# A change to a kernel

A Trainium2 kernel in raw Bass. Each change is traced through the code before it is run; then its result is given, and at the end why.

## The inputs

From the reference program:

~~~python
D_MODEL = 1024
BATCH = 1
SEQ = 256
DEPTH = 2
GRID_W = 64
CTX_LEN = 256
ROPE_THETA = 10000.0
NORM_EPS = 1e-6
SUBLN_EPS = 1e-5
LN_EPS = 1e-5
Q_BLOCK = 128
A_GROUPS = 8
A_WIDTH = D_MODEL // 2
A_GROUP_DIM = A_WIDTH // A_GROUPS
A_CHUNK = 128
B_HEADS = 4
B_HEAD_DIM = 64
B_V_DIM = 2 * B_HEAD_DIM
B_WIDTH = B_HEADS * B_V_DIM
B_QK = B_HEADS * 2 * B_HEAD_DIM
EVEN_IN = 3 * A_WIDTH + 2 * B_QK + 2 * B_WIDTH
EVEN_MIX = A_WIDTH + B_WIDTH
EVEN_SPLITS = (A_WIDTH, 2 * A_WIDTH, 3 * A_WIDTH, 3 * A_WIDTH + B_QK,
               3 * A_WIDTH + 2 * B_QK, 3 * A_WIDTH + 2 * B_QK + B_WIDTH)
C_HEADS = 8
C_NOPE = 128
C_ROPE = 64
C_V = 128
C_Q_RANK = 256
C_KV_RANK = 128
C_WIDTH = C_HEADS * C_V
ODD_IN = C_Q_RANK + C_KV_RANK + C_ROPE + C_WIDTH
ODD_SPLITS = (C_Q_RANK, C_Q_RANK + C_KV_RANK, C_Q_RANK + C_KV_RANK + C_ROPE)
N_EVEN = (DEPTH + 1) // 2
N_ODD = DEPTH // 2
F32 = jnp.float32
HEAD_DIM = 64
HEADS_A = 8
HEADS_B = 8
HEADS_C = 8
WIDTH = HEADS_A * HEAD_DIM
def setup_inputs(seed=0):
    out = dict(first_inputs(seed))
    for name, value in second_inputs(seed + 1).items():
        if name != "x":
            out[name + "_2"] = value
    return out
def setup_inputs(seed=0):
    import zlib
    import numpy as np
    out = dict(_drawn_inputs(seed))
    spreads = {}
    factors = {'norm_w': 8.0,
     'ada_b': 5.768,
     'a_bs': 8.0,
     'a_ln_w': 8.0,
     'a_ln_b': 8.0,
     'b_lq1': 8.0,
     'b_lk1': 4.053,
     'b_lq2': 189.136,
     'b_lk2': 8.0,
     'b_subln_w': 8.0,
     'c_q_norm_w': 8.0,
     'c_wq_b': 2.697,
     'c_kv_norm_w': 8.0,
     'final_w': 2.702,
     'norm_gain_2': 4.118,
     'forget_bias_2': 2.866}
    for name, (base, spread) in spreads.items():
        noise = np.random.default_rng([zlib.crc32(name.encode()), seed]).standard_normal(out[name].shape)
        drawn = base * np.exp(spread * noise) if base else spread * noise
        out[name] = __import__('jax').numpy.asarray(drawn.astype(out[name].dtype))
    for name, factor in factors.items():
        out[name] = (out[name] * factor).astype(out[name].dtype)
    return out
~~~

## The kernel

This version passes the check below. Parts that the changes do not touch are left out, as marked.

~~~python
from contextlib import ExitStack
import numpy as np
import concourse.bass as bass
import concourse.mybir as mybir
F32 = mybir.dt.float32
F32R = mybir.dt.float32r
I32 = mybir.dt.int32
ALU = mybir.AluOpType
ACT = mybir.ActivationFunctionType
AX_X = mybir.AxisListType.X
P = 128
D = 1024
KT = D // P
SEQ = 256
TOK = 512
LAT, CTX = slice(0, SEQ), slice(SEQ, TOK)
NORMED, EARLY = (LAT, CTX), (CTX, LAT)
GRID_W = 64
NORM_EPS = 1e-6
# ... lines 20 to 23 left out
C_HEADS, C_NOPE, C_ROPE, C_V = 8, 128, 64, 128
C_Q_RANK, C_KV_RANK = 256, 128
C_QH = C_NOPE + C_ROPE
MLA_SCALE = float(C_QH) ** -0.5
QK_SCALE = 0.125
# ... lines 29 to 39 left out
NRAW, NSPLIT, NBANK = 4, 3, 3
WEL = 1024
V_C, V_CCTX, V_NORM, V_ADAB, V_FINAL, V_GAIN2, V_SUBLN, V_QN, V_KVN, V_END = (
    0, 8, 16, 32, 80, 88, 104, 105, 107, 108)
K_AXC, K_AXS, K_PRC, K_PRS, K_ID, K_MASK, K_CUM, K_END = 0, 256, 512, 768, 1024, 1152, 1408, 1664
# ... lines 45 to 49 left out
    half = B_HEAD_DIM // 2
# ... lines 51 to 70 left out
def block1_chunks():
# ... lines 72 to 75 left out
    l1 = [("cq", 0), ("cq", 1), ("cz", 0), ("cz", 1), ("cz", 2), ("cz", 3), ("ckv", 0), ("kr", 0),
          ("wq", 0), ("wkv", 0), ("wq", 1), ("wkv", 1), ("wq", 2), ("wq", 3)]
    l1 += [("cz", m) for m in range(4, 8)] + [("oout", m) for m in range(KT)]
# ... lines 79 to 88 left out
    for half in range(2):
# ... lines 90 to 92 left out
                out += [("g", NTRIP - 4 + m) for m in range(4)]
    return out + [("out", m) for m in range(KT)]
def chunk_groups(name, i):
# ... lines 96 to 106 stand in the diff
        return []
    if name == "merge":
        return [("merge", (i[0], i[1], n), "act") for n in range(2)]
    if name == "branch":
        return [("y", (i[0], i[1], n), "dve") for n in range(2)]
# ... lines 112 to 118 stand in the diff
L0_CHUNKS, L1_CHUNKS = block1_chunks()
B2_CHUNKS = block2_chunks()
C0, C1, C2 = len(L0_CHUNKS), len(L1_CHUNKS), len(B2_CHUNKS)
B1_CHUNKS = L0_CHUNKS + L1_CHUNKS
CB = C0 + C1
# ... lines 124 to 138 left out
G1_OF = {(k, i): g for g, (k, i, e, c) in enumerate(G1)}
# ... lines 140 to 164 left out
L1_PAIR = {10 + p: p for p in range(NPAIR1)}
# ... lines 166 to 175 left out
MIX_ORDER = [i for s in sorted(L0_SPLITS) for i in L0_SPLITS[s]]
L1_FREE = L1_CHUNKS.index(("wq", 0))
WKV_SLOT = [L1_CHUNKS.index(("wkv", i)) for i in range(2)]
# ... lines 179 to 184 left out
LAT_SLOT = L1_CHUNKS.index(("kr", 0))
# ... lines 186 to 275 left out
        b, half, j = i
# ... lines 277 to 287 left out
        b, half, j = i
# ... lines 289 to 304 left out
def build_program(nc, t, out):
    with ExitStack() as ctx:
# ... lines 307 to 310 left out
        def sem(name):
            return ctx.enter_context(nc.semaphore(name))
# ... lines 313 to 323 left out
        vec = sb("vec", [P, V_END])
# ... lines 325 to 329 left out
        expd = sb("expd", [P, 2, TOK])
# ... lines 331 to 335 left out
        ntmp = sb("ntmp", [P, 4, SEQ])
        rs_v = ntmp[:, 0:2, :].rearrange("p a n -> p (a n)")
        rs_t = terms2[:, :, :].rearrange("p a n -> p (a n)")
        rs = sb("rs", [P, TOK])
        col = sb("col", [P, 4, 4])
        gain2_0 = sb("gain2_0", [P, KT])
        small = sb("small", [P, 64])
# ... lines 343 to 345 left out
        ident = const[:, K_ID:K_ID + P]
# ... lines 347 to 360 left out
        ws_t = expd[:, :, :].rearrange("p a (g q) -> p (a g) q", q=P)
        kr_o = work[:, 0:512]
        qn_o = work[:, 512:2560].rearrange("p (h n) -> p h n", h=C_HEADS)
        qr_o = work[:, 2560:3584].rearrange("p (h n) -> p h n", h=4)
        kn_o = work[:, 3584:7680].rearrange("p (h n) -> p h n", h=C_HEADS)
# ... lines 366 to 372 stand in the diff
        NQK = 4
        q_h = work[:, 0:1024].rearrange("p (r n) -> p r n", r=NQK)
        k_h = work[:, 1024:2048].rearrange("p (r n) -> p r n", r=NQK)
# ... lines 376 to 380 left out
        y_tmp = ntmp[:, :, :].rearrange("p (n a) c -> p n (a c)", n=2)
# ... lines 382 to 384 left out
        soft = [neg_s[:, 0, :], neg_s[:, 1, :], expd[:, 0, 0:384], expd[:, 1, 0:384]]
# ... lines 386 to 409 left out
        pj, sc, tr, ac = ps("pj", [P, NBANK, 512]), ps("sc", [P, 2, 512]), ps("tr", [P, 2, 512]), ps("ac", [P, 512])
# ... lines 411 to 415 left out
        ones_set, eps_set, lam_set = sem("ones_set"), sem("eps_set"), sem("lam_set")
# ... lines 417 to 424 left out
        freed = {"act": sem("freed_act"), "dve": sem("freed_dve")}
# ... lines 426 to 432 left out
        act_step, dve_step = sem("act_step"), sem("dve_step")
# ... lines 434 to 436 left out
        sc_mix, sc_mixed = sem("sc_mix"), sem("sc_mixed")
        pr_set, m_hi_set, m_lo_set = sem("pr_set"), sem("m_hi_set"), sem("m_lo_set")
        sc_done, max_set, exp_set, prob_set = sem("sc_done"), sem("max_set"), sem("exp_set"), sem("prob_set")
# ... lines 440 to 448 stand in the diff
        ctx_sums, ctx_rows = ac[:, 2:4], sc[:, 1, CTX]
        q_sums, kv_sums = ac[:, 8:10], ac[:, 16:20]
        q_stat, kv_stat = lnst[:, 0:3, 0:2], lnst[:, 0:3, 4:8]
# ... lines 452 to 464 left out
        def bank(g):
            return pj[:, g % NBANK, :]
        def value_bank(name, n):
            return (bank(n) if name == "av" else (sc[:, 0, :], sc[:, 1, :], ac[:, :])[n]) if n < 3 else tr[:, 1, :]
        def layer_gain(lay, k):
            c = V_GAIN2 + KT * lay + k
            return vec[:, c:c + 1] if lay else gain2_0[:, k:k + 1]
# ... lines 472 to 515 left out
        def group_bank_free(eng, g, lay):
# ... lines 517 to 519 left out
            if g >= NBANK:
                who = groups[g - NBANK][2]
                base = 0 if lay is None else FREED1[who] + lay * FREED2[who]
                eng.wait_ge(freed[who], base + free[g - NBANK])
        def proj_ready(eng, g, lay):
            eng.wait_ge(proj_done, (g if lay is None else GB + lay * NG2 + g) + 1)
        def freed_at(g, lay):
            groups, free = (G1, FREE1) if lay is None else (G2, FREE2)
            who = groups[g][2]
            return freed[who], (0 if lay is None else FREED1[who] + lay * FREED2[who]) + free[g]
# ... lines 530 to 575 left out
        def _(sp):
# ... lines 577 to 580 left out
            def load_raw(r):
# ... lines 582 to 584 left out
                dst = raw[:, r % NRAW, 0:flat_len(r)].rearrange("p (k m) -> p k m", k=src.shape[1])
# ... lines 586 to 639 left out
        def _(act):
            steps = [0]
            def after(ins):
                steps[0] += 1
                ins.then_inc(act_step, 1)
                act.wait_ge(act_step, steps[0])
# ... lines 646 to 700 left out
            def value_evacuate(name, n):
                act.wait_ge(value_done, 4 * VALUE_NAMES.index(name) + n + 1)
                dst = (vt_e if name == "av" else v_e)[:, n, :]
# ... lines 704 to 724 left out
            def l0_turned(use):
# ... lines 726 to 734 left out
                else:
# ... lines 736 to 739 left out
                    nc.scalar.activation(expd[:, i % 2, :], src, ACT.Copy, scale=subln).then_inc(tr_free, 1)
            def rope_input(i, dst_scale, src):
                if i >= 2:
                    act.wait_ge(rope_out, i - 1)
                nc.scalar.activation(rope[:, i % 2, :], src, ACT.Copy, scale=dst_scale).then_inc(rope_in, 1)
            def l0_evacuate(c):
# ... lines 746 to 753 left out
                if kind == "au":
                    nc.scalar.activation(gate_e[:, i, :], src, ACT.Gelu).then_inc(freed["act"], 1)
                elif kind in ("bq", "bk"):
                    n = 2 * i + (kind == "bk")
                    scale = QK_SCALE if kind == "bq" else 1.0
                    dst = q_e if kind == "bq" else k_e
                    rope_input(n, scale, src[:, LAT])
                    nc.scalar.activation(dst[:, i, CTX], src[:, CTX], ACT.Copy, scale=scale).then_inc(freed["act"], 1)
                else:
                    n = i + 4 * (kind == "az")
                    if n >= 2:
                        prev = L0_CHUNKS[c - 2]
                        act.wait_ge(*freed_at(G1_OF[prev], None))
                    nc.scalar.activation(tanh[:, n % 2, :], src, ACT.Tanh, scale=0.5).then_inc(tanh_set, 1)
            def l0_exp(u):
                keys = unit_cols(u)
                nk = keys.stop - keys.start
                for a in range(2):
                    n = 2 * u + a
                    act.wait_ge(max_set, 2 * u + 4 if u % 4 == 2 else n + 1)
                    if u >= 1:
                        act.wait_ge(prob_set, u)
                    nc.scalar.activation(expd[:, a, 0:nk], sc[:, a, keys], ACT.Exp, bias=small[:, n % 8:n % 8 + 1],
                                         accum_out=small[:, 8 + n % 8:9 + n % 8]).then_inc(exp_set, 1)
            def product_hi(i):
                n = MIX_ORDER.index(i)
                act.wait_ge(pr_set, n + 1)
                nc.scalar.activation(m_hi[:, TOK * i:TOK * i + TOK], prod_e[:, n % NMIX, :], ACT.Copy).then_inc(m_hi_set, 1)
            n_turn = TR1_OF[("ws", 0)]
            for s in range(L0_IN + L0_DRAIN):
# ... lines 784 to 786 left out
                for u in L0_UNITS.get(s - 2, []):
                    act.wait_ge(pv_done, slot_units(L0_UNITS, u)[-1] + 1)
                    nc.scalar.activation(o_e[:, u // 4, P * (u % 4):P * (u % 4) + P], ac[:, P * (u % 4):P * (u % 4) + P],
                                         ACT.Copy).then_inc(o_set, 1)
# ... lines 791 to 805 left out
                if s == LN_RSTD:
                    act.wait_ge(ln_stat, 4)
                    after(nc.scalar.activation(lnst[:, :, 0], lnst[:, :, 7], ACT.Ln, bias=eps_ln[:, 0:1]))
                    nc.scalar.activation(lnst[:, :, 1], lnst[:, :, 0], ACT.Exp, scale=-0.5).then_inc(ln_rstd, 1)
# ... lines 810 to 816 left out
                if s == LAM_SLOT:
                    act.wait_ge(lam_set, 2)
                    nc.scalar.activation(small[:, 34:36], small[:, 32:34], ACT.Exp).then_inc(lam_exp, 1)
# ... lines 820 to 824 left out
            for m in range(KT + 1):
                if m >= 1:
                    cols = slice(0, TOK) if m <= HALVED else LAT
                    act.wait_ge(*freed_at(G1_OF[("eout", m - 1)], None))
# ... lines 829 to 836 left out
            split_hi(C0)
            context_square(HALVED)
            split_hi(C0 + 1)
            context_square(HALVED + 1)
            act.wait_ge(amod_set, 10)
            def l1_norm_hi(v0, v1):
                for v in range(v0, v1):
                    k, half = norm_tile(1, v)
                    norm_hi(2 * KT + v, k, (LAT, CTX)[half], mod[:, 1, k, half:half + 1])
            l1_norm_hi(0, KT - 2)
            split_hi(C0 + 2)
# ... lines 848 to 852 left out
                act.wait_ge(pv_done, 16 + i // 2)
                turned(use, prob_t[:, i % 2, :], src)
            def l1_evacuate(c):
# ... lines 856 to 871 stand in the diff
                    elif kind == "cz":
# ... lines 873 to 880 stand in the diff
                        j = 9 + i
                        act.wait_ge(rope_out, j - 1)
                        nc.scalar.activation(rope[:, j % 2, :], src[:, 0:SEQ], ACT.Copy, scale=MLA_SCALE)\
                            .then_inc(freed["act"], 1)
            for s in range(L1_IN + L1_DRAIN):
                if 1 <= s < L1_FREE:
                    split_hi(C0 + s + AHEAD)
# ... lines 888 to 890 left out
                p = L1_PAIR.get(s - 3)
                if p is not None:
                    heads, q = slice(p // 2 * 2, p // 2 * 2 + 2), slice(P * (p % 2), P * (p % 2) + P)
                    act.wait_ge(pr_set, 8 + p + 1)
# ... lines 895 to 908 stand in the diff
                    l1_turned(n_turn)
                    n_turn += 1
                if L1_FREE <= s < L1_IN:
                    for c in late_splits(s):
                        split_hi(C0 + c + AHEAD)
                if s in L1_PAIR:
                    for u in (2 * L1_PAIR[s], 2 * L1_PAIR[s] + 1):
# ... lines 916 to 923 stand in the diff
                if m >= 1:
                    act.wait_ge(*freed_at(G1_OF[("oout", m - 1)], None))
                    early_h_hi(0, m - 1)
                    square(2, m - 1, x_t[:, m - 1, LAT], SEQ)
                    nc.scalar.activation(scr[:, (m - 1) % 2, SEQ:TOK], x_t[:, m - 1, LAT], ACT.Square,
                                         scale=vec[:, V_FINAL + m - 1:V_FINAL + m]).then_inc(sq_done, 1)
                if m == MISC_M:
                    misc_split_hi(0)
            for lay in range(LAYERS_2):
                def h_evacuate(c):
                    for kind, i, _ in chunk_groups(*B2_CHUNKS[c]):
                        g = G2_OF[(kind, i)]
                        src = bank(g)[:, 0:SEQ]
                        if kind in ("y", "out"):
                            continue
                        proj_ready(act, g, lay)
                        if kind == "qi":
                            nc.scalar.activation(qi_h[:, i, :], src, ACT.Copy).then_inc(freed["act"], 1)
                        elif kind in ("q", "k"):
                            scale = QK_SCALE if kind == "q" else 1.0
                            if BRANCH_ORDER[i // 4] == FORGET:
                                dst = q_h if kind == "q" else k_h
                                nc.scalar.activation(dst[:, i % NQK, :], src, ACT.Copy, scale=scale).then_inc(freed["act"], 1)
                            else:
                                h_rope_input(rope_free(i), kind == "k", scale, src)
                        elif kind == "v":
# ... lines 950 to 952 left out
                            nc.scalar.activation(v_h[:, n, :], bank(g), ACT.Copy).then_inc(freed["act"], 1)
                        elif kind == "g":
                            if i >= 2:
                                act.wait_ge(*freed_at(G2_OF[("g", i - 2)], lay))
                            if i < 2:
                                act.wait_ge(is_acc, lay * 16 + (12 if i == 0 else 16))
                            nc.scalar.activation(tanh[:, i % 2, 0:SEQ], src, ACT.Tanh, scale=0.5).then_inc(tanh_set, 1)
                        elif kind == "merge":
                            b, half, n = i
                            q = 3 * half + b
                            if q >= 2:
                                act.wait_ge(*freed_at(G2_OF[("y", ((q - 2) % 3, (q - 2) // 3, n))], lay))
                            nc.scalar.activation(gate_h[:, gate_slot(b, half, n), :], bank(g), ACT.Tanh, scale=0.5)\
                                .then_inc(freed["act"], 1)
                def h_rope_input(n, place, scale, src):
                    act.wait_ge(rope_out, ROPES1 + lay * ROPES2 + n)
                    nc.scalar.activation(rope[:, int(place), :], src, ACT.Copy, scale=scale).then_inc(freed["act"], 1)
                def h_turned(use):
# ... lines 971 to 977 left out
                    elif kind == "mt":
# ... lines 979 to 982 left out
                        nc.scalar.activation(hi, tiles, ACT.Copy, scale=0.5).then_inc(tr_free, 1)
# ... lines 984 to 990 left out
                nc.scalar.activation(misc_sb, ac[few_rows, 0:SEQ], ACT.Copy).then_inc(misc_set, 1)
                nc.scalar.activation(ki_h[0:HEAD_DIM, :], ac[0:HEAD_DIM, 0:SEQ], ACT.Copy)
                nc.scalar.activation(ki_h[HEAD_DIM:P, :], ac[0:HEAD_DIM, 0:SEQ], ACT.Copy).then_inc(misc_set, 1)
                n_turn2 = 0
                for s in range(B2_IN + B2_DRAIN):
                    if lay == LAST and s - 1 in RESIDUAL_SLOT:
                        n = RESIDUAL_SLOT[s - 1]
                        act.wait_ge(x_turned, n + 1)
                        nc.scalar.activation(y_tok[:, n % 2, y_cols(n // 2)], sc[:, n % 2, :], ACT.Copy).then_inc(x_copied, 1)
# ... lines 1000 to 1007 left out
                    if s >= 2 and s - 2 < C2 and s <= B2_IN + 1 and B2_CHUNKS[s - 2][0] == "g":
                        i = B2_CHUNKS[s - 2][1]
                        act.wait_ge(og_set, lay * NTRIP + i + 1)
                        nc.scalar.activation(g_hi[:, i, :], ntmp[:, 2 * (i % 2) + 1, :], ACT.Copy).then_inc(g_hi_set, 1)
# ... lines 1012 to 1025 left out
                    if s in IDX_SLOT:
                        m = IDX_SLOT[s]
                        act.wait_ge(is_done, lay * (HEADS // 2) + m + 1)
                        if m == 3:
                            act.wait_ge(*freed_at(G2_OF[("g", 0)], lay))
                        for n in (2 * m, 2 * m + 1):
                            if n >= 2:
                                act.wait_ge(is_acc, lay * 16 + 2 * (n - 1))
                            nc.scalar.activation(relu[:, n % 2, :], sc[:, n % 2, 0:384], ACT.Relu).then_inc(is_relu, 1)
# ... lines 1035 to 1058 left out
            def last_square(half, n):
                act.wait_ge(*freed_at(y_group(half, n), LAST))
                nc.scalar.activation(scr[:, n, :], y_tok[:, n, y_cols(half)], ACT.Square,
                                     accum_out=y_squares[:, 2 * half + n:2 * half + n + 1]).then_inc(y_sq, 1)
# ... lines 1063 to 1082 left out
        def _(dve):
            steps = [0]
            def after(ins):
                steps[0] += 1
                ins.then_inc(dve_step, 1)
                dve.wait_ge(dve_step, steps[0])
# ... lines 1089 to 1237 left out
            def l0_evacuate(c):
# ... lines 1239 to 1246 left out
                elif kind == "az":
                    dst = product_place(i)
# ... lines 1249 to 1252 left out
            def l0_max(u):
                if u % 4 == 3:
                    return
                for a in range(2):
                    n = 2 * u + a
                    if u % 4 == 2:
                        dve.wait_ge(sc_done, n + 3)
                        two = small[:, 4:8].rearrange("p (e a) -> p a e", a=2)
                        nc.vector.tensor_reduce(two[:, a, :], sc[:, a, :].rearrange("p (e k) -> p e k", e=2), AX_X, ALU.max,
                                                negate=True).then_inc(max_set, 2)
# ... lines 1263 to 1266 left out
            def l0_normalise(u):
# ... lines 1268 to 1274 left out
                dst = prob[:, u % 2, 0:nk]
# ... lines 1276 to 1360 left out
            dve.wait_ge(*freed_at(G1_OF[("adat", 19)], None))
            modulation(1, 0, KT, 10)
            for m in range(KT + 1):
                if m >= 1:
# ... lines 1365 to 1371 left out
                    last.then_inc(freed["dve"], 1)
# ... lines 1373 to 1408 left out
            split_lo(C0 + 2)
            context_residual(HALVED + 2)
            def latent_rsqrt(stat, sums, count, done):
                dve.wait_ge(lat_mm, done)
                after(nc.vector.tensor_scalar(stat[:, 0, :], sums, 1.0 / count, NORM_EPS, ALU.mult, ALU.add))
                column_rsqrt(stat[:, 2, :], stat[:, 0, :], stat[:, 1, :]).then_inc(lat_col, 1)
# ... lines 1415 to 1418 left out
            def l1_evacuate(c):
                for kind, i, _ in chunk_groups(*L1_CHUNKS[c]):
                    g = G1_OF[(kind, i)]
                    if kind == "kr":
                        dve.wait_ge(rope_in, 9)
                        rotate(rope[:, 0, :], kr_o[:, LAT], ax_cos, ax_sin, AX_SHUFFLE)
                    elif kind == "qr":
                        dve.wait_ge(*freed_at(g, None))
# ... lines 1427 to 1449 stand in the diff
                    latent_rsqrt(q_stat, q_sums, C_Q_RANK, 1)
                if 1 <= s < L1_FREE:
                    split_lo(C0 + s + AHEAD)
                if s == 3:
# ... lines 1454 to 1467 stand in the diff
                    dve.wait_ge(m_hi_set, 8 + p + 1)
                    nc.vector.tensor_tensor(mix_o[1][:, heads, q], prod_o[:, :, q], mix_o[0][:, heads, q].bitcast(F32),
# ... lines 1470 to 1483 stand in the diff
                    heads, q = slice(p // 2 * 2, p // 2 * 2 + 2), slice(P * (p % 2), P * (p % 2) + P)
                    dve.wait_ge(pv_done, 16 + p + 1)
                    nc.vector.scalar_tensor_tensor(
                        prod_o[:, :, q], ac[:, SEQ * (p % 2):SEQ * (p % 2) + SEQ].rearrange("p (e n) -> p e n", e=2), 0.5,
                        x_t[:, heads, SEQ + P * (p % 2):SEQ + P * (p % 2) + P], ALU.mult, ALU.mult).then_inc(pr_set, 1)
                if s in L1_PAIR:
                    for u in (2 * L1_PAIR[s], 2 * L1_PAIR[s] + 1):
                        j = (32 + u) % 8
                        dve.wait_ge(exp_set, 32 + u + 1)
                        if u >= 2:
                            dve.wait_ge(tr_done, TR1_OF[("p1", u - 2)] + 1)
                        after(nc.vector.reciprocal(small[:, 16 + j:17 + j], small[:, 8 + j:9 + j]))
                        nc.vector.tensor_scalar(prob[:, u % 2, :], expd[:, u % 2, :], small[:, 16 + j:17 + j], None, ALU.mult)\
                            .then_inc(prob_set, 1)
                if L1_FREE <= s <= L1_IN:
                    for c in late_splits(s):
                        split_lo(C0 + c + AHEAD)
            nc.vector.tensor_tensor(gain2_0[:], vec[:, V_FINAL:V_FINAL + KT], vec[:, V_GAIN2:V_GAIN2 + KT], ALU.mult)\
                .then_inc(gain_set, 1)
            dve.wait_ge(gain_set, 1)
            for m in range(KT + 1):
                if m >= 1:
                    g = G1_OF[("oout", m - 1)]
                    proj_ready(dve, g, None)
                    nc.vector.scalar_tensor_tensor(x_t[:, m - 1, LAT], bank(g)[:, LAT], mod[:, 1, 2 * KT + m - 1, 0:1],
                                                   x_t[:, m - 1, LAT], ALU.mult, ALU.add).then_inc(freed["dve"], 1)
# ... lines 1510 to 1520 left out
            for lay in range(LAYERS_2):
                masks = (mask[:, P:SEQ], mask)
                def h_evacuate(c):
                    for kind, i, _ in chunk_groups(*B2_CHUNKS[c]):
                        g = G2_OF[(kind, i)]
                        if kind == "k" and BRANCH_ORDER[i // 4] != FORGET:
                            dve.wait_ge(*freed_at(g, lay))
                            rotate_two(rope[:, :, :], qk_h[:, i % NQK, :, :], pr_cos, pr_sin, PR_SHUFFLE)
                        elif kind == "g":
# ... lines 1530 to 1532 left out
                            nc.vector.scalar_tensor_tensor(a, tanh[:, i % 2, 0:SEQ], 1.0, bank(g)[:, 0:SEQ], ALU.add,
                                                           ALU.mult).then_inc(freed["dve"], 1)
                            dve.wait_ge(*freed_at(g, lay))
                            dve.wait_ge(o2_set, lay * NDUO + i // 2 + 1)
                            nc.vector.scalar_tensor_tensor(b, a, 0.5, o_h[:, i, :], ALU.mult, ALU.mult).then_inc(og_set, 1)
                        elif kind == "y":
                            b, half, n = i
                            proj_ready(dve, g, lay)
                            dve.wait_ge(*freed_at(G2_OF[("merge", i)], lay))
                            dst = acc_h[:, n, :] if b == 0 else y_tmp[:, n, :]
                            if (b, half) == (0, 1):
                                dve.wait_ge(tr_done, merge_turned(lay, 0, n)[0] + 1)
                            nc.vector.scalar_tensor_tensor(dst, gate_h[:, gate_slot(b, half, n), :], 1.0, bank(g), ALU.add,
                                                           ALU.mult).then_inc(freed["dve"], 1)
                            if b:
                                dve.wait_ge(*freed_at(g, lay))
                                add = nc.vector.tensor_tensor(acc_h[:, n, :], acc_h[:, n, :], dst, ALU.add)
# ... lines 1550 to 1553 left out
                        elif kind == "out":
# ... lines 1555 to 1557 left out
                            nc.vector.tensor_tensor(x_t[:, i, LAT], bank(g)[:, 0:SEQ], x_t[:, i, LAT], ALU.add)\
                                .then_inc(freed["dve"], 1)
# ... lines 1560 to 1575 left out
                def head_scores(u):
# ... lines 1577 to 1581 left out
                    for i, (a, b) in enumerate(tile_cols):
                        bias = sel[:, a:b] if branch == SELECT else masks[i]
                        col = 2 * (u % 4) + i
                        nc.vector.tensor_tensor_reduce(soft[u % 4][:, a:b], bank_s[:, u % 2, a:b], bias, -1.0, 3e38, ALU.add,
                                                       ALU.min, small[:, col:col + 1]).then_inc(neg_set, 1)
                def head_reciprocal(u):
                    j = 2 * (u % 4)
                    dve.wait_ge(exp2_set, lay * 48 + 2 * u + 2)
                    nc.vector.reciprocal(small[:, 16 + j:18 + j], small[:, 8 + j:10 + j]).then_inc(recip_set, 1)
# ... lines 1591 to 1594 left out
                def h_norm(k0, k1):
                    for k in range(k0, k1):
                        u = 4 * KT + lay * KT + k
                        if k < KT:
                            nc.vector.scalar_tensor_tensor(ntmp[:, u % 4, :], x_t[:, k, LAT], layer_gain(lay, k),
                                                           sc[:, 0, factor], ALU.mult, ALU.mult).then_inc(n_tmp, 1)
# ... lines 1601 to 1713 left out
            def last_gained(n):
                dve.wait_ge(y_sq, n + 1)
                part = nc.vector.tensor_scalar(col[:, 1, 2 + n:3 + n], y_squares[:, n:n + 1], 1.0 / D, NORM_EPS, ALU.mult, ALU.add)
# ... lines 1717 to 1741 left out
        def _(pe):
# ... lines 1743 to 1778 left out
            def project(c, lay=None, part=(0.0, 1.0), moving=None, order=range(KT)):
                chunks = B1_CHUNKS if lay is None else B2_CHUNKS
                of = G1_OF if lay is None else G2_OF
                if part[0] == 0:
                    pe.wait_ge(lo_done, pos(c, lay) + 1)
                for kind, i, _ in chunk_groups(*chunks[c]):
                    g = of[(kind, i)]
                    terms, n = chunk_terms(kind, i, c, lay)
                    kt = len(terms)
                    k0, k1 = int(part[0] * kt), int(part[1] * kt)
                    if k0 == 0:
                        group_bank_free(pe, g, lay)
                    for n_k in range(k0, k1):
                        k = order[n_k]
                        if moving is not None:
                            pe.wait_ge(moving[0], moving[1](k))
                        last = products(bank(g)[:, 0:n], terms[k], n_k == 0, n_k == kt - 1)
                    if k1 == kt:
                        last.then_inc(proj_done, 1)
# ... lines 1798 to 1911 left out
            def l0_scores(u):
                h, i = u // 4, u % 4
                keys = slice(0, TOK) if i < 2 else CTX
# ... lines 1915 to 1917 left out
                for a in range(2):
                    if u == 0:
                        pe.wait_ge(sc_mixed, 4)
                    else:
                        pe.wait_ge(exp_set, 2 * u - 1 + a)
# ... lines 1923 to 1930 left out
            def turn_probs(use, ready, src, nk):
                pe.wait_ge(*ready)
# ... lines 1933 to 2004 left out
            early, ready = 7 / KT, (m_lo_set, lambda k: MIX_ORDER.index(k) + 1)
# ... lines 2006 to 2015 left out
            for m in range(HALVED, KT):
                g = G1_OF[("eout", m)]
                pe.wait_ge(lo_done, L0_IN + m + 1)
                group_bank_free(pe, g, None)
                half_project(m, LAT, bank(g)[:, LAT]).then_inc(proj_done, 1)
            pe.wait_ge(tr_free, TR1_OF[("p1", 0)])
            for m in range(HALVED, KT):
# ... lines 2023 to 2025 left out
                elif m == HALVED + 1:
# ... lines 2027 to 2033 left out
            def l1_scores(p):
                hp, q = p // 2, slice(P * (p % 2), P * (p % 2) + P)
                if p % 2 == 0:
# ... lines 2037 to 2042 stand in the diff
                for e in range(2):
                    rows = slice(64 * e, 64 * e + 64)
                    last = nc.tensor.matmul(sc[:, e, :], qr_o[rows, hp, q], kr_o[rows, :], start=False, stop=True)
                last.then_inc(sc_done, 1)
            def l1_values(p):
                pe.wait_ge(tr_free, TR1_OF[("p1", 2 * p + 1)] + 1)
                pe.wait_ge(pr_set, 8 + p)
                if p % 4 == 0:
                    pe.wait_ge(*freed_at(G1_OF[("vm", (p // 4, 3))], None))
                for e in range(2):
                    h, c0 = p // 2 * 2 + e, SEQ * (p % 2) + P * e
                    for n in range(4):
                        last = nc.tensor.matmul(ac[:, c0:c0 + P], v_o[:, n, P * h:P * h + P], prob_t[:, e, P * n:P * n + P],
                                                start=(n == 0), stop=(n == 3))
                last.then_inc(pv_done, 1)
# ... lines 2058 to 2067 stand in the diff
                for m in tiles:
                    project(C0 + L1_IN + m, part=(a / KT, b / KT), moving=(m_lo_set, lambda k: 8 + k // 2 * 2 + 2))
            for s in range(L1_IN):
                if s in L1_PAIR:
                    l1_scores(L1_PAIR[s])
                if s - 1 in L1_PAIR:
                    l1_turn(L1_PAIR[s - 1])
                if s < L1_IN:
                    name = L1_CHUNKS[s][0]
# ... lines 2077 to 2101 stand in the diff
                        for i in range(2):
                            last = nc.tensor.matmul(ctx_sums[:, i:i + 1], scr[:, (KT - 1) % 2, SEQ + P * i:SEQ + P * i + P],
                                                    ones[:, 0:1], start=False, stop=(i == 1))
                        last.then_inc(ctx_mm, 1)
                        project(C0 + s, part=(0.5, 1.0))
                    elif s == 3:
                        project(C0 + s, part=(0.0, 0.75))
                        pe.wait_ge(ctx_col, 1)
                        for i in range(2):
                            last = nc.tensor.matmul(ctx_rows[:, P * i:P * i + P], col[:, 2, 2 + i:3 + i].broadcast_to([P, P]),
                                                    ident, start=True, stop=True)
# ... lines 2113 to 2119 stand in the diff
                        last = nc.tensor.matmul(q_sums[:, i % 2:i % 2 + 1], scr[:, i // 2, P * (i % 2):P * (i % 2) + P],
                                                ones[:, 0:1], start=(i == 0), stop=(i == 3))
                    last.then_inc(lat_mm, 1)
                if s - 1 in L1_PAIR:
                    l1_values(L1_PAIR[s - 1])
# ... lines 2125 to 2132 left out
            for m in range(3, KT):
                project(C0 + L1_IN + m)
            for lay in range(LAYERS_2):
# ... lines 2136 to 2150 left out
                def duo_scores(n):
                    forget, decay = BRANCH_ORDER[n // 2] == FORGET, decays[lay]
                    pairs = ((2 * n, sc), (2 * n + 1, tr))
                    if forget:
                        pe.wait_ge(*freed_at(G2_OF[("k", 2 * n + 1)], lay))
# ... lines 2156 to 2180 left out
                def duo_values(n):
                    pe.wait_ge(tr_free, TB + lay * NT2 + TR2_OF[("p", 4 * n + 3)] + 1)
                    if n % 2 == 0:
                        pe.wait_ge(*freed_at(G2_OF[("v", (n // 2, 1))], lay))
# ... lines 2185 to 2213 left out
                for s in range(B2_IN):
# ... lines 2215 to 2221 left out
                    ready = None
                    if (kind, i) == ("q", 0):
                        ready = (n_lo, lambda k: 4 * KT + lay * KT + k + 1)
# ... lines 2225 to 2325 left out
~~~

## The check

Each version is built for the chip and then run in the instruction-level simulator with its race detector on. The run must end, and the outputs must be finite and agree with the reference within bounds. A version can fail by a data race, a semaphore race, a deadlock, NaN or inf, wrong values, a read of memory that it has not written, or a refusal by the build. The simulator fills memory that was never written with NaN and refuses most reads of bytes that still belong to an earlier tile. The race detector takes semaphore waits and drains, with what follows from them, as order. Queue order serves between TensorE's matmuls and transposes, except in the row-tile case below; on another engine it does not order a compute instruction's write after an earlier compute instruction's read, whatever the distance. It also counts as data races, when nothing orders them, two engines on one PSUM bank and 32-partition quadrant, reads included; two matmuls from different row tiles of one tiling mode into one bank and quadrant; and two Pool instructions in which different Q7 cores both read or both write the same 16 partitions, the cores being counted from each operand's start partition. A wait on an engine's compute instruction covers its earlier compute instructions. Most reads of SBUF or PSUM bytes last written under another tensor's name are refused, padding included.

## Change 1, to the kernel above

~~~diff
--- before.py
+++ after.py
@@ -96,11 +96,10 @@
     if name in VALUE_NAMES:
         return []
     last = {"au": "act", "bq": "act", "bk": "act", "az": "dve", "bz": "dve", "eout": "dve",
-            "ckv": "act", "kr": "act", "cq": "act", "cz": "dve", "oout": "dve",
+            "ckv": "dve", "kr": "act", "cq": "dve", "cz": "dve", "oout": "dve",
             "qi": "act", "q": "act", "k": "act", "g": "dve", "out": "dve"}
     if name == "wkv":
-        keys = [("kn", 4 * i + j, "dve" if 4 * i + j in DVE_KEYS else "act") for j in range(4)]
-        return keys + [("vm", (i, t), "dve") for t in range(4)]
+        return [("kn", 4 * i + j, "dve") for j in range(4)] + [("vm", (i, t), "act") for t in range(4)]
     if name == "wq":
         return [("qn", 2 * i, "act"), ("qn", 2 * i + 1, "act"), ("qr", i, "act")]
     if is_partial(name, i):
@@ -112,7 +111,6 @@
     if name == "v":
         return [("v", (i[0], n), "act") for n in range(2)]
     return [(name, i, last[name])]
-DVE_KEYS = (4, 5)
 VALUE_NAMES = ("av", "bv")
 def is_partial(name, i):
     return (name == "v" and i[1] < 3) or (name == "merge" and i[2] < 3) or (name == "branch" and i[2] < 1)
@@ -366,7 +364,6 @@
         v_o = work[:, 7680:11776].rearrange("p (n c) -> p n c", n=4)
         prod_o = work[:, 11776:12288].rearrange("p (a n) -> p a n", a=2)
         mix_o = [w[:, 0:C_HEADS * SEQ].rearrange("p (h n) -> p h n", h=C_HEADS) for w in (m_hi, m_lo)]
-        ckv_o, cq_o = expd[:, 0, :], expd[:, 1, :].rearrange("p (k n) -> p k n", k=2)
         kvn_hi, kvn_lo = m_hi[:, 2048:2560], m_lo[:, 2048:2560]
         cqn_hi = m_hi[:, 2560:3072].rearrange("p (k n) -> p k n", k=2)
         cqn_lo = m_lo[:, 2560:3072].rearrange("p (k n) -> p k n", k=2)
@@ -440,9 +437,8 @@
         pv_done, o_set = sem("pv_done"), sem("o_set")
         hs_sq, hs_sum, hs_scaled = sem("hs_sq"), sem("hs_sum"), sem("hs_scaled")
         subln = small[:, 56:57]
-        lat_tmp, lat_hi, lat_lo, lat_sq, lat_rs = (
-            sem("lat_tmp"), sem("lat_hi"), sem("lat_lo"), sem("lat_sq"), sem("lat_rs"))
-        lat_mm, lat_col = sem("lat_mm"), sem("lat_col")
+        lat_hi, lat_sq, lat_rs = sem("lat_hi"), sem("lat_sq"), sem("lat_rs")
+        lat_mm, lat_col, kv_row = sem("lat_mm"), sem("lat_col"), sem("kv_row")
         ctx_done, ctx_res, ctx_sq, ctx_part, ctx_mm, ctx_col, ctx_rs = (
             sem("ctx_done"), sem("ctx_res"), sem("ctx_sq"), sem("ctx_part"), sem("ctx_mm"), sem("ctx_col"), sem("ctx_rs"))
         ctx_bank = [sc[:, 1, 0:SEQ], tr[:, 0, 0:SEQ], tr[:, 1, 0:SEQ]]
@@ -856,16 +852,17 @@
                 for kind, i, engine in chunk_groups(*L1_CHUNKS[c]):
                     g = G1_OF[(kind, i)]
                     src = bank(g)
-                    if kind == "vm" or (kind == "kn" and engine == "dve"):
+                    if kind == "kn":
                         continue
                     proj_ready(act, g, None)
                     if kind == "ckv":
                         act.wait_ge(lat_mm, 1)
                         nc.scalar.activation(scr[:, 0, :], src, ACT.Square).then_inc(lat_sq, 1)
-                        nc.scalar.activation(ckv_o, src, ACT.Copy).then_inc(freed["act"], 1)
+                        nc.scalar.activation(kvn_hi, src, ACT.Copy, scale=vec[:, V_KVN:V_KVN + 1]).then_inc(lat_hi, 1)
                     elif kind == "cq":
                         nc.scalar.activation(scr[:, i, 0:SEQ], src[:, 0:SEQ], ACT.Square).then_inc(lat_sq, 1)
-                        nc.scalar.activation(cq_o[:, i, :], src[:, 0:SEQ], ACT.Copy).then_inc(freed["act"], 1)
+                        nc.scalar.activation(cqn_hi[:, i, :], src[:, 0:SEQ], ACT.Copy, scale=vec[:, V_QN + i:V_QN + i + 1])\
+                            .then_inc(lat_hi, 1)
                     elif kind == "kr":
                         rope_input(8, 1.0, src[:, LAT])
                         nc.scalar.activation(kr_o[:, CTX], src[:, CTX], ACT.Copy).then_inc(freed["act"], 1)
@@ -873,8 +870,11 @@
                         if i >= 2:
                             act.wait_ge(*freed_at(G1_OF[("cz", i - 2)], None))
                         nc.scalar.activation(tanh[:, i % 2, 0:SEQ], src[:, 0:SEQ], ACT.Tanh, scale=0.5).then_inc(tanh_set, 1)
-                    elif kind == "kn":
-                        nc.scalar.activation(kn_o[:, i, :], src, ACT.Copy).then_inc(freed["act"], 1)
+                    elif kind == "vm":
+                        half, n = i
+                        act.wait_ge(lat_col, 2)
+                        nc.scalar.activation(v_o[:, n, 512 * half:512 * half + 512], src, ACT.Copy,
+                                             scale=kv_stat[:, 2, n:n + 1]).then_inc(freed["act"], 1)
                     elif kind == "qn":
                         nc.scalar.activation(qn_o[:, i, :], src[:, 0:SEQ], ACT.Copy, scale=MLA_SCALE).then_inc(freed["act"], 1)
                     elif kind == "qr":
@@ -895,14 +895,11 @@
                     nc.scalar.activation(mix_o[0][:, heads, q], prod_o[:, :, q], ACT.Copy).then_inc(m_hi_set, 1)
                 if 1 <= s <= L1_IN:
                     l1_evacuate(s - 1)
-                if s == LAT_SLOT + 1:
-                    act.wait_ge(lat_tmp, 3)
-                    nc.scalar.activation(kvn_hi, ntmp[:, 0:2, :].rearrange("p a n -> p (a n)"), ACT.Copy).then_inc(lat_hi, 1)
+                if s == WKV_SLOT[0]:
+                    act.wait_ge(lat_rs, 1)
+                    nc.scalar.activation(rs[:], sc[:, 0, :], ACT.Copy).then_inc(kv_row, 1)
                 if s in L1_NORM:
                     l1_norm_hi(max(KT, L1_NORM[s][0] - 1), L1_NORM[s][1] - 1)
-                if s == LAT_SLOT:
-                    act.wait_ge(lat_tmp, 2)
-                    nc.scalar.activation(cqn_hi, ntmp[:, 2:4, :], ACT.Copy).then_inc(lat_hi, 1)
                 if s == L1_IN:
                     split_hi(C0 + s + AHEAD)
                 while n_turn < TB and TURNS1[n_turn][0] == s and TR1[n_turn][0] in PROBS:
@@ -916,8 +913,10 @@
                         act.wait_ge(max_set, 32 + u + 1)
                         act.wait_ge(prob_set, 16 + u - 1)
                         n = 32 + u
+                        q = L1_PAIR[s] % 2
                         nc.scalar.activation(expd[:, u % 2, :], sc[:, u % 2, :], ACT.Exp, bias=small[:, n % 8:n % 8 + 1],
-                                             accum_out=small[:, 8 + n % 8:9 + n % 8]).then_inc(exp_set, 1)
+                                             scale=q_stat[:, 2, q:q + 1], accum_out=small[:, 8 + n % 8:9 + n % 8])\
+                            .then_inc(exp_set, 1)
             for m in range(KT + 1):
                 if 1 <= m < KT:
                     split_hi(C0 + L1_IN + m + AHEAD)
@@ -1427,23 +1426,23 @@
                         rotate(rope[:, (9 + i) % 2, :], qr_o[:, i, :], ax_cos, ax_sin, AX_SHUFFLE)
                     elif kind == "cz":
                         silu_times_2(g, 8 + i, x_t[:, i, CTX], SEQ)
-                    elif kind == "vm":
-                        half, n = i
-                        proj_ready(dve, g, None)
-                        nc.vector.tensor_scalar(v_o[:, n, 512 * half:512 * half + 512], bank(g), 1.0, None, ALU.mult)\
+                    elif kind == "cq":
+                        dve.wait_ge(lat_hi, i + 1)
+                        nc.vector.scalar_tensor_tensor(cqn_lo[:, i, :], bank(g)[:, 0:SEQ], vec[:, V_QN + i:V_QN + i + 1],
+                                                       cqn_hi[:, i, :].bitcast(F32), ALU.mult, ALU.subtract)\
                             .then_inc(freed["dve"], 1)
+                    elif kind == "ckv":
+                        dve.wait_ge(lat_hi, 3)
+                        nc.vector.scalar_tensor_tensor(kvn_lo, bank(g), vec[:, V_KVN:V_KVN + 1], kvn_hi.bitcast(F32), ALU.mult,
+                                                       ALU.subtract).then_inc(freed["dve"], 1)
+                    elif kind == "kn" and i < 4:
+                        keys_evacuate(i)
             def keys_evacuate(i):
                 g = G1_OF[("kn", i)]
                 proj_ready(dve, g, None)
-                nc.vector.tensor_scalar(kn_o[:, i, :], bank(g), 1.0, None, ALU.mult).then_inc(freed["dve"], 1)
+                dve.wait_ge(kv_row, 1)
+                nc.vector.tensor_tensor(kn_o[:, i, :], bank(g), rs[:], ALU.mult).then_inc(freed["dve"], 1)
             for s in range(L1_IN + L1_DRAIN):
-                if s == LAT_SLOT + 1:
-                    dve.wait_ge(lat_rs, 2)
-                    nc.vector.scalar_tensor_tensor(ntmp[:, 0:2, :].rearrange("p a n -> p (a n)"), ckv_o,
-                                                   vec[:, V_KVN:V_KVN + 1], sc[:, 0, :], ALU.mult, ALU.mult).then_inc(lat_tmp, 1)
-                    dve.wait_ge(lat_hi, 2)
-                    nc.vector.tensor_tensor(kvn_lo, ntmp[:, 0:2, :].rearrange("p a n -> p (a n)"), kvn_hi.bitcast(F32),
-                                            ALU.subtract).then_inc(lat_lo, 1)
                 if s == 2:
                     context_rsqrt()
                 if s == CQ_STAT + 2:
@@ -1454,14 +1453,6 @@
                     dve.wait_ge(ctx_rs, 1)
                 if s in L1_NORM:
                     l1_norm(*L1_NORM[s])
-                if s == LAT_SLOT:
-                    dve.wait_ge(lat_rs, 1)
-                    for k in range(2):
-                        nc.vector.scalar_tensor_tensor(ntmp[:, 2 + k, :], cq_o[:, k, :], vec[:, V_QN + k:V_QN + k + 1],
-                                                       sc[:, 1, LAT], ALU.mult, ALU.mult).then_inc(lat_tmp, 1)
-                    latent_rsqrt(kv_stat, kv_sums, C_KV_RANK, 2)
-                    dve.wait_ge(lat_hi, 1)
-                    nc.vector.tensor_tensor(cqn_lo, ntmp[:, 2:4, :], cqn_hi.bitcast(F32), ALU.subtract).then_inc(lat_lo, 1)
                 p = L1_PAIR.get(s - 3)
                 if p is not None:
                     heads, q = slice(p // 2 * 2, p // 2 * 2 + 2), slice(P * (p % 2), P * (p % 2) + P)
@@ -1470,14 +1461,17 @@
                                             ALU.subtract).then_inc(m_lo_set, 1)
                 if 1 <= s <= L1_IN:
                     l1_evacuate(s - 1)
+                if s == LAT_SLOT:
+                    latent_rsqrt(kv_stat, kv_sums, C_KV_RANK, 2)
                 if s in L1_PAIR:
                     dve.wait_ge(sc_done, 32 + L1_PAIR[s] + 1)
                     for u in (2 * L1_PAIR[s], 2 * L1_PAIR[s] + 1):
                         n = 32 + u
-                        nc.vector.tensor_reduce(small[:, n % 8:n % 8 + 1], sc[:, u % 2, :], AX_X, ALU.max, negate=True)\
-                            .then_inc(max_set, 1)
+                        top, q = small[:, n % 8:n % 8 + 1], L1_PAIR[s] % 2
+                        after(nc.vector.tensor_reduce(top, sc[:, u % 2, :], AX_X, ALU.max, negate=True))
+                        nc.vector.tensor_scalar(top, top, q_stat[:, 2, q:q + 1], None, ALU.mult).then_inc(max_set, 1)
                 if s == WKV_SLOT[1]:
-                    for i in DVE_KEYS:
+                    for i in range(4, C_HEADS):
                         keys_evacuate(i)
                 p = L1_PAIR.get(s - 2)
                 if p is not None:
@@ -2037,6 +2031,8 @@
                     pe.wait_ge(rope_out, 9 + hp + 1)
                     pe.wait_ge(*freed_at(G1_OF[("qr", hp)], None))
                     pe.wait_ge(*freed_at(G1_OF[("kn", 2 * hp + 1)], None))
+                if p == 0:
+                    pe.wait_ge(kv_row, 1)
                 pe.wait_ge(exp_set, 32 + 2 * p)
                 for e in range(2):
                     nc.tensor.matmul(sc[:, e, :], qn_o[:, 2 * hp + e, q], kn_o[:, 2 * hp + e, :], start=True, stop=False)
@@ -2058,10 +2054,10 @@
             def l1_turn(p):
                 for u in (2 * p, 2 * p + 1):
                     turn_probs(TR1_OF[("p1", u)], (prob_set, 16 + u + 1), prob[:, u % 2, :], TOK)
-            def latent_spread(dst, stat, nt, value):
-                pe.wait_ge(lat_col, value)
-                for i in range(nt):
-                    last = nc.tensor.matmul(dst[:, P * i:P * i + P], stat[:, 2, i:i + 1].broadcast_to([P, P]), ident,
+            def keys_spread(dst):
+                pe.wait_ge(lat_col, 2)
+                for i in range(4):
+                    last = nc.tensor.matmul(dst[:, P * i:P * i + P], kv_stat[:, 2, i:i + 1].broadcast_to([P, P]), ident,
                                             start=True, stop=True)
                 last.then_inc(lat_rs, 1)
             def out_part(tiles, a, b):
@@ -2077,25 +2073,19 @@
                     ready = None
                     if name == "ckv":
                         ready = (n_lo, lambda k: 3 * KT + k + 1)
-                    elif name == "wkv":
-                        ready = (lat_lo, lambda k: 2)
-                    elif name == "wq":
-                        ready = (lat_lo, lambda k: 1)
                     if s == 0:
                         for k in range(KT):
                             for c in range(2):
                                 project(C0 + c, moving=(n_lo, lambda j: 2 * KT + j + 1), part=(k / KT, (k + 1) / KT))
                     elif s == LAT_SLOT:
                         project(C0 + s, part=(0.0, 0.25))
-                        latent_spread(sc[:, 1, :], q_stat, 2, 1)
+                        pe.wait_ge(lat_col, 1)
                         pe.wait_ge(lat_sq, 3)
                         for i in range(4):
                             last = nc.tensor.matmul(kv_sums[:, i:i + 1], scr[:, 0, P * i:P * i + P], ones[:, 0:1], start=(i == 0),
                                                     stop=(i == 3))
                         last.then_inc(lat_mm, 1)
-                        project(C0 + s, part=(0.25, 0.875))
-                        latent_spread(sc[:, 0, :], kv_stat, 4, 2)
-                        project(C0 + s, part=(0.875, 1.0))
+                        project(C0 + s, part=(0.25, 1.0))
                     elif s == 2:
                         project(C0 + s, part=(0.0, 0.5))
                         pe.wait_ge(ctx_sq, 3)
@@ -2113,7 +2103,11 @@
                         last.then_inc(ctx_rs, 1)
                         project(C0 + s, part=(0.75, 1.0))
                     elif s >= 2:
+                        if name in ("wq", "wkv"):
+                            pe.wait_ge(*freed_at(G1_OF[("cq", 1) if name == "wq" else ("ckv", 0)], None))
                         project(C0 + s, moving=ready)
+                        if s == LAT_SLOT + 1:
+                            keys_spread(sc[:, 0, :])
                 if s == CQ_STAT:
                     pe.wait_ge(lat_sq, 2)
                     for i in range(4):
~~~

### Trace

1. Hunks in order.
- `chunk_groups`: `ckv`, `cq` and all `kn` freed by `dve`, `vm` by `act`. `DVE_KEYS`, `ckv_o` and `cq_o` go.
- Semaphores: `lat_tmp`, `lat_lo` go, `kv_row` comes.
- ACT `l1_evacuate`: `kvn_hi`, `cqn_hi` written straight from the banks; `vm` written with scale `kv_stat`.
- ACT slot 9: `sc[:, 0, :]` to `rs`. `Exp` gets scale `q_stat`.
- DVE: `cqn_lo`, `kvn_lo` from the banks; `kn` times `rs`; kv `latent_rsqrt` moves behind `l1_evacuate`; the max is multiplied by `q_stat`; keys 4 to 7 at slot 11.
- PE: `kv_row` wait before pair 0, `keys_spread` after slot 8's project, q spread removed, `wq`/`wkv` wait on `freed`.

2. Slots from `l1`: cq 0,1; cz 2 to 5; ckv 6; kr 7; wq0 8; wkv0 9; wq1 10; wkv1 11; wq2, wq3 12, 13; cz 14 to 17. So `LAT_SLOT`=7, `WKV_SLOT`=[9, 11], pairs at slots 10 to 17.

3. Algebra. The RMS factor is per token, the gain per latent row. Latents now carry the gain only. `qn` and `qr` both come from cq, so r_q multiplies the whole score row; `q_stat[:, 2, p % 2]` sits on the query partitions and matches `q = P * (p % 2)`. Keys need r_kv per column: `rs` gives it on `kn` only, and `kr` was never normalised. Values have tokens on partitions: `kv_stat[:, 2, n:n+1]` fits `v_o[:, n, ...]`. The top is -max, times a positive r_q, so the bias is -r_q·max and Exp sees r_q(s-max). Rope is linear, so delaying r_q past it is exact. Values hold.

4. Freed counts. Are increments issued in group order? DVE: cq0, cq1, cz0 to cz3, ckv (slot 7), kn0 to kn3 (slot 10), kn4 to kn7 (slot 11), cz4 onward. ACT: kr, qn0, qn1, qr0, vm(0,0..3) at slot 10, qn2, qn3, qr1 at slot 11, vm(1,0..3) at slot 12. Both match the order of chunks. The lines that form `FREE1` are left out; the group tuple carries its engine, and counting in order fits every use.

5. cq written at slot 1 instead of slot 7. Is `m_hi[:, 2560:3072]` still read? It is layer 0's product chunk 5, read by the `eout` matmuls, the context halves included. Those stand before the PE slot loop. ACT does `proj_ready(act, g, None)` for cq0, and a wait on that PE instruction covers earlier ones. In the loop, slots 2 and 3 add only `ctx_sums` from `scr` and `ctx_rows` from `col`. DVE's own reads of `m_hi` fed `m_lo_set`, which PE used earlier. `cqn_lo` in `m_lo` waits `lat_hi` i+1, so it inherits the same order. Closed.

6. `lat_hi`: cq0 gives 1, cq1 2, ckv 3. DVE waits 1, 2, 3. Each comes from the Copy issued behind the Square, so ACT's reads of the bank are over before DVE reads it: no bank conflict. PE's `wq` waits for cq1 freed, whose DVE instruction followed `lat_hi` 2; `wkv` likewise with 3. Operands: one PSUM input, one SBUF input and a [P,1] scalar; `subln` already serves as a pointer scale for Copy.

7. Early slots for a cycle. cz1 (PE slot 3) needs cq0 freed by DVE slot 1, which needs only ACT slot 1. cz2 (slot 4) needs cq1, DVE slot 2, behind `context_rsqrt`; that rests on `ctx_mm` after half of PE slot 2, whose bank was used by a group before cq0. DVE slot 3's `ctx_rs` needs PE slot 3 only. No cycle.

8. Slots 7 to 9. ACT slot 7: `lat_mm` 1, Square gives `lat_sq` 3, Copy gives `lat_hi` 3. DVE slot 7: frees ckv, then waits `lat_mm` 2. PE slot 7: a quarter of kr, `lat_col` 1, `lat_sq` 3, the sums, `lat_mm` 2. The kept `lat_col` 1 orders the `ac` write after DVE's read of `q_sums`. PE slot 8: qn0 needs cz3, qn1 needs ckv, qr0 needs kr (ACT slot 8); then `lat_col` 2 and the spread. ACT slot 9 first evacuates wq0, then waits `lat_rs` 1, raises `kv_row` 1. No cycle.

9. `sc` bank 0: can the spread meet an earlier reader? `lat_col` 2 now lies behind more DVE work than before, so DVE norm reads are covered. ACT's read waits `lat_rs`; pair 0's matmuls wait `kv_row` 1, and the next pair's wait `exp_set` 34. Bank 1 has lost a writer.

10. `rs`: does ACT's write hit live data? Norm chunks for ckv (PE slot 6 needs `n_lo` 3·KT+8) are finished by DVE before slot 7's rsqrt, which the write follows. DVE reads wait `kv_row` 1. Block 2's writes of `rs` are left out; DVE's last read is at slot 11, followed by many cross-engine waits.

11. Slots 9 to 12 with three banks. kn3 needs kn0, DVE slot 10, which waits `kv_row` from ACT slot 9. vm(0,0) needs kn1, vm(0,3) needs vm(0,0), ACT slot 10, whose `lat_col` 2 is old. Pair 0 scores need kn1 and qr0. PE slot 11: kn4, kn5, kn6 need qn2, qn3, qr1 from ACT slot 11. kn7 needs kn4: DVE slot 11 first takes pair 1's max (`sc_done` 34, PE issued it before project), then keys. vm(1,0..2) need kn5, kn6, kn7; vm(1,3) needs vm(1,0), ACT slot 12. ACT slot 11's Exps need only maxima issued before the keys. DVE reaches slot 12's `pv_done` 17 afterwards. Pair 2 waits `exp_set` 36, from ACT slot 11. It runs on; the exact slots of `TURNS1` are left out, but `l1_turned` needs PE turns issued ahead of the project.

12. Same-engine DVE read-after-write: top is written, `after(...)` waits `dve_step`, then it is read in place. That wait also covers the older `q_stat` write. `max_set` rises once per unit, as ACT expects. ACT reads `q_stat` after `lat_col` 2 in the vm evacuation. `q_stat` uses columns 0:2 and `kv_stat` 4:8 of `lnst`, so the kv pass does not overwrite it.

13. Changed writers of `work`. `kn_o` by DVE: `kv_row` covers ACT, `proj_ready` covers PE. `v_o` by ACT: `lat_col` 2 covers DVE, `proj_ready` PE. l1_values waits vm(p//4, 3), now on ACT's count, at p=0 and p=4, matching heads 0 to 3 and 4 to 7.

14. `expd` without the latents: u=0 waits only `prob_set` 15, and unit 15 of layer 0 also read `expd`. Is that race open? ACT has since waited on layer-1 projections, which follow that unit's probs on PE, and on `lat_col` 2, a DVE instruction after that read. Closed. In `ntmp` a use is removed, and its next writers lie in block 2, after DVE has waited on ACT many times.

15. Weighing: no fault found. The riskiest access is the early write of `cqn_hi` over layer 0's products, closed by `proj_ready(act, g, None)`; next is ACT's write of `rs`, where `act.wait_ge(lat_rs, 1)` orders its read of `sc[:, 0, :]` behind the spread. Left-out lines around `rs`, `lnst` and the turn slots are the remaining risk. The forecast is that the version passes.

Verdict before the run: it passes the check (chance of passing: 85 in 100).

### Result

The version passed the check.

## Why change 1 passed

A near version failed with a data race:

~~~text
PsumBankConflict: PSUM bank conflict (core 0): PE WRITE(ac) and the earlier DVE READ(ac) both use PSUM bank 7, partitions 0-31, and nothing orders them: the earlier instruction is DVE instruction #451 and engine PE is only synchronized with DVE instructions through #450.
Prior Instruction I-4106 : DVE TensorScalarPtr wait:S[lat_mm]>=1 out=[dt.float32@lnst_set:[[32, 128], [1, 2]]] in=[dt.float32@ac_set+8:[[512, 128], [1, 2]], 0.00390625, 0.000001] op0=AluOpType.mult reverse0=False op1=AluOpType.add reverse1=False apply_transpose=False is_tensor_scalar_addr=False is_scalar_tensor_tensor=False is_tensor_tensor_scan=False negate_second_output=False  update:S[dve_step]++1
[cut]
~~~

From that version to this one:

~~~diff
--- before.py
+++ after.py
@@ -2080,4 +2080,5 @@
                     elif s == LAT_SLOT:
                         project(C0 + s, part=(0.0, 0.25))
+                        pe.wait_ge(lat_col, 1)
                         pe.wait_ge(lat_sq, 3)
                         for i in range(4):
~~~

The kernel holds because PE's matmuls into `kv_sums = ac[:, 16:20]` come after DVE's read of `q_sums = ac[:, 8:10]`. The columns are disjoint, but both lie in one bank. By the check's rule and the PSUM page, bank and quadrant decide, not the address.

In the kernel before the change, `latent_spread(sc[:, 1, :], q_stat, 2, 1)` stood before these matmuls and held `pe.wait_ge(lat_col, value)` with value 1. The change removes that spread. The line that keeps the order is `pe.wait_ge(lat_col, 1)`: `column_rsqrt(...)` raises `lat_col` after `after(...)` has waited for the read.

The near version lacks exactly this line. Its `pe.wait_ge(lat_sq, 3)` comes from ACT, whose Square waits only for `lat_mm` 1 and PE's projection. The same `lat_mm` 1 releases DVE's read, so this wait on ACT says nothing about that DVE read.

The message names that read: I-4106, two columns at `ac_set+8`, factor 0.00390625 = 1/256 (`C_Q_RANK`), updating `dve_step`. DVE #451 is unordered, since PE is synchronized only through #450. The PE instruction is printed only as `WRITE(ac)`; it is likely the first `kv_sums` matmul.

On a chip. No chip run of this version is shown, and a pass in the simulator leaves that open.

The trace in hindsight. The forecast was right. Step 8 decided it: `lat_col` 1 "orders the `ac` write after DVE's read of `q_sums`", just what the near run shows. Step 15 ranked other accesses as riskiest.

Step 11, "ACT slot 11's Exps need only maxima": they also wait `prob_set` 17 and 18 (u = 2, 3), met by pair 0's probabilities in DVE slot 10, so no cycle.

Step 14, "u=0 waits only `prob_set` 15": it also waits `max_set` 33, a later DVE instruction than unit 15's probabilities, which closes the doubt directly.

Steps 4, 9, 10 and 11 leaned on left-out lines for `FREE1`, the readers of `sc` and `rs`, and `TURNS1`. The pass settles those doubts for the check.

To carry over. When a change removes a PE step that held a semaphore wait, check whether later PE writes to the same PSUM bank relied on it against another engine's read, even at disjoint columns. A wait on a third engine released by the same semaphore does not replace it.
